# A change to a kernel

A Trainium2 kernel in Tile for eight cores. Each change is traced through the code before it is run; then its result is given, and at the end why.

## The inputs

From the reference program:

~~~python
D_MODEL = 1024
BATCH = 1
SEQ = 256
DEPTH = 2
GRID_W = 64
CTX_LEN = 256
HEAD_DIM = 64
RET_HEADS = 4
RET_DK = 64
RET_DV = 128
RET_CHUNK = 128
NA_HEADS = 8
NA_ROWS = 8
NA_COLS = 16
GQA_Q_HEADS = 8
GQA_KV_HEADS = 2
GQA_GROUP = GQA_Q_HEADS // GQA_KV_HEADS
Q_BLOCK = 128
D_FF = 4 * D_MODEL
ROPE_BASE = 10000.0
NORM_EPS = 1e-6
NEG_INF = -1e30
RET_QK_W = RET_HEADS * RET_DK
RET_V_W = RET_HEADS * RET_DV
NA_W = NA_HEADS * HEAD_DIM
GQA_Q_W = GQA_Q_HEADS * HEAD_DIM
GQA_KV_W = GQA_KV_HEADS * HEAD_DIM
SPLIT_SIZES = (RET_QK_W, RET_QK_W, RET_V_W, RET_V_W, NA_W, NA_W, NA_W,
               GQA_Q_W, GQA_KV_W, GQA_KV_W, D_MODEL, D_MODEL, D_MODEL)
SPLIT_POINTS = tuple(int(v) for v in np.cumsum(SPLIT_SIZES)[:-1])
IN_W = int(sum(SPLIT_SIZES))
kernel_name = "hybrid_retention_natten_gqa_dit_block"
_drawn_inputs = setup_float32
def setup_float32(seed: int = 0) -> dict:
    key = jax.random.key(0)
    ks = jax.random.split(key, 24)
    f32 = jnp.float32
    d = D_MODEL
    def nrm(k, shape, scale):
        return jax.random.normal(k, shape, f32) * scale
    decay_base = jnp.log(2.0 ** (5.0 + jnp.arange(RET_HEADS, dtype=f32)) - 1.0)
    return {
        "x": nrm(ks[0], (BATCH, SEQ, d), 1.0),
        "c": nrm(ks[1], (BATCH, d), 1.0),
        "ctx": nrm(ks[2], (BATCH, CTX_LEN, d), 1.0),
        "c_ctx": nrm(ks[3], (d,), 1.0),
        "w_mod": nrm(ks[4], (DEPTH, d, 6 * d), 0.5 * d ** -0.5),
        "b_mod": nrm(ks[5], (DEPTH, 6 * d), 0.02),
        "g_pre_mix": 1.0 + nrm(ks[6], (DEPTH, d), 0.1),
        "g_post_mix": 1.0 + nrm(ks[7], (DEPTH, d), 0.1),
        "g_pre_mlp": 1.0 + nrm(ks[8], (DEPTH, d), 0.1),
        "g_post_mlp": 1.0 + nrm(ks[9], (DEPTH, d), 0.1),
        "w_in": nrm(ks[10], (DEPTH, d, IN_W), d ** -0.5),
        "ret_decay_logit": decay_base + nrm(ks[11], (DEPTH, 2, RET_HEADS), 0.1),
        "na_rel_bias": nrm(ks[12], (DEPTH, NA_HEADS, 2 * NA_ROWS - 1, 2 * NA_COLS - 1), 0.1),
        "gqa_q_norm": 1.0 + nrm(ks[13], (DEPTH, HEAD_DIM), 0.1),
        "gqa_k_norm": 1.0 + nrm(ks[14], (DEPTH, HEAD_DIM), 0.1),
        "w_br_ret": nrm(ks[15], (DEPTH, RET_V_W, d), RET_V_W ** -0.5),
        "w_br_na": nrm(ks[16], (DEPTH, NA_W, d), NA_W ** -0.5),
        "w_br_gqa": nrm(ks[17], (DEPTH, GQA_Q_W, d), GQA_Q_W ** -0.5),
        "w_out": nrm(ks[18], (DEPTH, d, d), d ** -0.5),
        "w_mlp_in": nrm(ks[19], (DEPTH, d, D_FF), d ** -0.5),
        "w_mlp_out": nrm(ks[20], (DEPTH, D_FF, d), D_FF ** -0.5),
    }
def setup_float32(seed=0):
    import zlib
    import numpy as np
    out = dict(_drawn_inputs(seed))
    spreads = {}
    factors = {'na_rel_bias': 8.0, 'gqa_q_norm': 8.0, 'gqa_k_norm': 8.0}
    for name, (base, spread) in spreads.items():
        noise = np.random.default_rng([zlib.crc32(name.encode()), seed]).standard_normal(out[name].shape)
        drawn = base * np.exp(spread * noise) if base else spread * noise
        out[name] = __import__('jax').numpy.asarray(drawn.astype(out[name].dtype))
    for name, factor in factors.items():
        out[name] = (out[name] * factor).astype(out[name].dtype)
    return out
def setup_inputs():
    return {k: jnp.asarray(v).astype(jnp.bfloat16) for k, v in setup_float32(0).items()}
~~~

## The kernel

This version passes the check below. Parts that the changes do not touch are left out, as marked.

~~~python
import numpy as np
import ml_dtypes
import concourse.bass as bass
from concourse import mybir
BF = mybir.dt.bfloat16
F32 = mybir.dt.float32
FH = mybir.dt.float16
A = mybir.AluOpType
AF = mybir.ActivationFunctionType
AX = mybir.AxisListType
G8 = [list(range(8))]
ALL = ("core_a", "core_b", "hbm")
EPS = 1e-6
DEBUG = True
def input_shard_spec():
    return {
        "na_rel_bias": (None, ALL, None, None),
        "ret_decay_logit": (None, None, ("core_a", "core_b")),
        "w_mlp_in": (None, None, ALL),
        "w_mlp_out": (None, ALL, None),
    }
def _consts():
# ... lines 23 to 30 left out
    def tab(a):
        return a.reshape(2, 128, 64).transpose(1, 0, 2).reshape(128, -1)
# ... lines 33 to 46 left out
    ident = np.eye(128)
# ... lines 48 to 53 left out
    kind = np.zeros((8, 128, 2))
# ... lines 55 to 58 left out
def kernel(tc, ins, outs):
    nc = tc.nc
    C = {k: nc.inline_tensor(v, name="cst_" + k) for k, v in _consts().items()}
    pid = nc.sync.partition_id()
    nc.scalar.preload_act_table_set("natural_log_exp_and_others")
    def after(dmas, inst):
        for d in (dmas if isinstance(dmas, list) else [dmas]):
            tc.add_manual_dep(d.ins, inst.ins.name, mybir.DependencyInfo(mybir.DependencyClass.Sync, mybir.DependencyReason.DATA), reason="load order")
    def order(inst, prev):
        tc.add_manual_dep(inst.ins, prev.ins.name, mybir.DependencyInfo(mybir.DependencyClass.NoSync, mybir.DependencyReason.DATA), reason="issue order")
    chain = []
    def wl(d, depth=2):
        if len(chain) >= depth:
            after(d, chain[-depth])
        chain.append(d)
        return d
    out = outs[0]
    from contextlib import ExitStack
    with ExitStack() as es:
# ... lines 78 to 80 left out
        wk = es.enter_context(tc.sbuf_pool(name="wk", bufs=1))
        lp = es.enter_context(tc.sbuf_pool(name="lp", bufs=2))
        pp = es.enter_context(tc.psum_pool(name="pp", bufs=1))
        def sb(pool, shape, dt, name, tag=None, bufs=None):
            kw = {}
            if bufs:
                kw["bufs"] = bufs
            return pool.tile(shape, dt, name=name, tag=tag or name, **kw)
        def psS(name):
            return pp.tile([128, 512], F32, name=name, tag="PS", bufs=4)
        def psP(name):
            return pp.tile([128, 512], F32, name=name, tag="PS", bufs=4)
        def psT(name, dt=BF):
            return pp.tile([128, 8, 128], dt, name=name, tag="T", bufs=2)
        def warm(n, prev):
            w_ = psS("warm")
            for _ in range(n):
                o_ = nc.tensor.matmul(w_[:, 0:384], ident, idf[:].rearrange("p a b -> p (a b)"), start=True, stop=True)
                if prev is not None:
                    order(o_, prev)
                    prev = None
        def psO(name):
            return pp.tile([128, 512], F32, name=name, tag="O", bufs=2)
# ... lines 104 to 108 left out
        ident, flip, ones, identh = idf[:, 0, :], idf[:, 1, :], idf[:, 2, :], identh_[:]
        def load_wmod0(l, dep=None):
            w = sb(wp, [128, 8, 768], BF, f"wmod{l}", tag="wmod")
            v = ins["w_mod"][l].rearrange("(p k) n -> p k n", k=8)
            for h in range(2):
                d_ = wl(nc.sync.dma_start(out=w[:, 4 * h:4 * h + 4, 0:256], in_=v[:, 4 * h:4 * h + 4, bass.ds(pid * 256, 256)]), 3)
                if dep is not None:
                    after(d_, dep)
            return w
        def load_wmod1(l):
            w = wmod[l]
            v = ins["w_mod"][l].rearrange("(p k) n -> p k n", k=8)
            for h in range(4):
                wl(nc.sync.dma_start(out=w[:, 2 * h:2 * h + 2, 256:768], in_=v[:, 2 * h:2 * h + 2, bass.ds(pid * 512 + 2048, 512)]), 4)
        def load_vecs(l, eng):
            vr = sb(con, [80, 128], BF, f"vr{l}")
            eng.dma_start(out=vr[0:48], in_=ins["b_mod"][l].rearrange("(k p) -> k p", p=128))
            for n, nm in enumerate(("g_pre_mix", "g_post_mix", "g_pre_mlp", "g_post_mlp")):
                eng.dma_start(out=vr[48 + 8 * n:56 + 8 * n], in_=ins[nm][l].rearrange("(k p) -> k p", p=128))
            return vr
        H64 = lambda e: bass.ds(e, 64)
        def load_win(l, dep=None):
# ... lines 131 to 141 left out
            for n, e in enumerate(offs):
                if n == 3 and l == 0:
                    load_x(2)
                    load_x(3)
                    load_gz(0, nc.sync)
                    nc.sync.dma_start(out=rope[:].rearrange("p a b c -> p (a b c)"), in_=C["rope"][:, :])
                d_ = wl(nc.sync.dma_start(out=w[:, :, n * 64:n * 64 + 64], in_=v[:, :, H64(e)]), 4)
                if dep is not None:
                    after(d_, dep)
            def gates(dep=None):
                for n in range(3):
                    d_ = wl(nc.sync.dma_start(out=wg[:, :, n * 128:128 + n * 128], in_=v[:, :, bass.ds(pid * 128 + (o_g + n * 1024), 128)]), 3)
                    if dep is not None:
                        after(d_, dep)
            return (w, wg), gates
        def load_wbr(l):
            w = sb(wp, [128, 12, 1024], BF, f"wbr{l}", tag="wbr")
            for h in range(2):
                for lo, nm in ((0, "w_br_gqa"), (64, "w_br_na")):
                    wl(nc.sync.dma_start(out=w[lo:lo + 64, 4 * h:4 * h + 4], in_=ins[nm][l].rearrange("(r p) n -> p r n", p=64)[:, 4 * h:4 * h + 4]), 4)
            for h in range(2):
                wl(nc.sync.dma_start(out=w[64 * h:64 * h + 64, 8:12], in_=ins["w_br_ret"][l].rearrange("(r p) n -> p r n", p=64)[:, 4 * h:4 * h + 4]), 4)
            return w
        def load_wout(l):
            w = sb(wp, [128, 8, 1024], BF, f"wout{l}", tag="wout")
            v = ins["w_out"][l].rearrange("(k p) n -> p k n", p=128)
            for h in range(8):
                wl(nc.sync.dma_start(out=w[:, h], in_=v[:, h]), 4)
            return w
        def load_w1(l):
            w1 = sb(wp, [128, 8, 512], BF, f"w1_{l}", tag="w1")
            v = ins["w_mlp_in"][l].rearrange("(k p) n -> p k n", p=128)
            for h in range(4):
                wl(nc.sync.dma_start(out=w1[:, 2 * h:2 * h + 2], in_=v[:, 2 * h:2 * h + 2]), 4)
            return w1
        def load_w2(l):
            w2 = sb(wp, [128, 4, 1024], BF, f"w2_{l}", tag="w2")
            v = ins["w_mlp_out"][l].rearrange("(k p) n -> p k n", p=128)
            for h in range(4):
                wl(nc.sync.dma_start(out=w2[:, h], in_=v[:, h]), 4)
            return w2
        wmod = {0: load_wmod0(0)}
        xin = sb(wk, [128, 4, 1024], BF, "xin", tag="part")
        xt = [xin[:, t] for t in range(4)]
        def load_x(t):
            src = ins["x"] if t < 2 else ins["ctx"]
            wl(nc.sync.dma_start(out=xt[t], in_=src[0, (t % 2) * 128:(t % 2) * 128 + 128, :]), 8)
        load_x(0)
        nc.sync.dma_start(out=identh_[:], in_=C["idh"][:, :])
        load_x(1)
        nc.sync.dma_start(out=idf[:].rearrange("p a b -> p (a b)"), in_=C["idf"][:, :])
        vr = {0: load_vecs(0, nc.gpsimd)}
        rope = sb(con, [128, 2, 2, 64], F32, "rope")
        bias_raw, gains, zlg = {}, {}, {}
        def load_small(l):
            br = sb(con, [128, 2, 256], BF, f"braw{l}")
            for r in range(4):
                s_ = bass.AP(ins["na_rel_bias"], l * 465 + (7 - r) * 31 - 48, [[1, 64], [31, 4], [1, 64]])
                nc.sync.dma_start(out=br[(r % 2) * 64:(r % 2) * 64 + 64, r // 2, :].rearrange("p (i k) -> p i k", i=4), in_=s_)
            bias_raw[l] = br
        def load_gz(l, eng):
            gn = sb(con, [128, 2, 64], BF, f"gain{l}")
            for n, nm in enumerate(("gqa_k_norm", "gqa_q_norm")):
                eng.dma_start(out=gn[:, n], in_=bass.AP(ins[nm], l * 64, [[0, 128], [1, 64]]))
            gains[l] = gn
            z = sb(con, [128, 2], BF, f"z{l}")
            eng.dma_start(out=z[:], in_=bass.AP(ins["ret_decay_logit"], l * 2, [[0, 128], [1, 2]]))
            zlg[l] = z
# ... lines 210 to 217 left out
        def rsqrt(dst, src, n, b=None):
            nc.scalar.activation(dst, src, AF.Ln, bias=epsc[0:dst.shape[0]], scale=1.0 / n)
            if b is None:
                nc.scalar.activation(dst, dst, AF.Exp, scale=-0.5)
            else:
                nc.scalar.activation(dst, dst, AF.Exp, scale=-0.5, bias=b)
        def sigmoid_(dst, src, tmp, eng):
            nc.scalar.activation(tmp, src, AF.Exp, scale=-1.0)
            eng.tensor_scalar(tmp, tmp, 1e18, 1.0, op0=A.min, op1=A.add)
            nc.scalar.activation(tmp, tmp, AF.Ln)
            return nc.scalar.activation(dst, tmp, AF.Exp, scale=-1.0)
# ... lines 229 to 234 left out
        def ag(dst, src, pat, n=16, form="repeat", stream=None):
            with tc.collective(replica_groups=G8, shared_outs=[dst], sems=1) as cc:
                cc.remote_dma_broadcast_einops(dst, src, remote_sem=cc.sems[0], **{form: pat})
                cc.wait_inc(cc.sems[0], 16, acquire=[dst])
        mod = {}
        vTs = {}
        def mod_compute(l, parts, prev=None, defer=False):
            blocks = list(range(0 if 0 in parts else 2, 6 if 1 in parts else 2))
            nb = len(blocks)
            mp = (psO if defer else psP)(f"modps{l}{parts[0]}")
            for n, j in enumerate(blocks):
                for k in range(8):
                    o_ = nc.tensor.matmul(mp[:, 2 * n:2 * n + 2], wmod[l][:, k, j * 128:j * 128 + 128], silT[:, :, k], start=(k == 0), stop=(k == 7))
                    if prev is not None and n == 0 and k == 0:
                        order(o_, prev)
            mo = sb(con, [128, 2 * nb], F32, f"mo{l}{parts[0]}")
            cp = nc.vector.tensor_copy(mo[:], mp[:, 0:2 * nb])
            mg = sb(con, [128, 8, 2 * nb], F32, f"mg{l}{parts[0]}")
            if defer:
                return lambda dep: mod_finish(l, parts, mo, mg, dep)
            mod_finish(l, parts, mo, mg)
            return cp
        def mod_finish(l, parts, mo, mg, dep=None):
            ag(mg[:], mo[:], "R p c -> S p R c")
            if parts == (0,):
                mod_vt(l)
                fin.append(lambda: mod_apply(l, parts, mg))
            else:
                mod_apply(l, parts, mg, dep)
        def mod_vt(l):
            vp = psT(f"vps{l}")
            nc.tensor.transpose(vp[:, 0, 0:80], vr[l][:], ident[0:80, 0:80])
            vT = sb(con, [128, 80], F32, f"vT{l}")
            nc.vector.tensor_copy(vT[:], vp[:, 0, 0:80])
            vTs[l] = vT
# ... lines 270 to 305 left out
        wl(nc.sync.dma_start(out=dexp[:].rearrange("p a b -> p (a b)"), in_=C["dexp"][:, :]))
        kind = sb(con, [128, 2], F32, "kind")
# ... lines 308 to 313 left out
        wbr = {0: load_wbr(0)}
        wout = {0: load_wout(0)}
# ... lines 316 to 319 left out
        hT0 = sb(wk, [128, 8, 512], FH, "hT0", tag="hT", bufs=2)
# ... lines 321 to 325 left out
        def startup_ops(op):
# ... lines 327 to 330 left out
            for t in range(4):
                est = (5.6, 6.9, 11.0, 11.8)[t]
                X = {}
                def f_sq(t=t):
                    if t % 2 == 0:
                        nc.scalar.activation(junk[:], xt[t], AF.Square, accum_out=xs[:, t:t + 1])
                    else:
                        nc.vector.scalar_tensor_tensor(junk2[:], xt[t], 1.0, xt[t], op0=A.mult, op1=A.mult, accum_out=xs[:, t:t + 1])
                def f_xh(t=t, X=X):
                    X["h"] = sb(lp, [128, 1024], FH, f"xh{t}", tag="xh")
                    nc.vector.tensor_scalar(X["h"][:], xt[t], xr[:, t:t + 1], None, op0=A.mult)
                def f_T(t=t, X=X):
                    X["p"] = psT(f"xtp{t}", FH)
                    for k in range(8):
                        nc.tensor.transpose(X["p"][:, k, :], X["h"][:, k * 128:k * 128 + 128], identh)
                def f_cp(t=t, X=X):
                    (nc.vector.tensor_copy if t % 2 == 0 else nc.scalar.copy)(xT[:, :, t * 128:t * 128 + 128], X["p"][:])
                sq = op("A" if t % 2 == 0 else "V", 1.05 if t % 2 == 0 else 1.14, f_sq, est=est)
                r = op("A", 0.42, lambda t=t: rsqrt(xr[:, t:t + 1], xs[:, t:t + 1], 1024), [sq])
                h = op("V", 0.4, f_xh, [r], alloc=("xh", f"xh{t}"))
                T_ = op("P", 0.86, f_T, [h], alloc=("T", f"xtp{t}"), free=[f"xh{t}"])
                xc[t] = op("V" if t % 2 == 0 else "A", 0.6 if t % 2 == 0 else 0.91, f_cp, [T_], free=[f"xtp{t}"])
            for kd in range(2):
                for k in range(8):
                    e = "A" if k in ((2, 5, 7) if kd == 0 else (3, 7)) else ("G" if kd == 1 and k in (2, 5) else "V")
                    def f_h(k=k, kd=kd, e=e):
                        o_ = hT0[:, k, kd * 256:kd * 256 + 256]
                        i_ = xT[:, k, kd * 256:kd * 256 + 256]
                        Ak, Bk = mod[0, 0][:, 8 + k, kd:kd + 1], mod[0, 0][:, k, kd:kd + 1]
                        if e == "A":
                            nc.scalar.activation(o_, i_, AF.Identity, bias=Bk, scale=Ak)
                        else:
                            (nc.gpsimd if e == "G" else nc.vector).tensor_scalar(o_, i_, Ak, Bk, op0=A.mult, op1=A.add)
                    hops[kd, k] = op(e, {"A": 0.5, "V": 0.26, "G": 0.53}[e], f_h, [mo, xc[2 * kd], xc[2 * kd + 1]])
                    hops[kd, k].boost = 10.0 if kd == 0 else 0.0
            return hops
        xres = sb(wk, [128, 8, 64], F32, "xres0")
        def residual0(prev):
            idk = sb(wk, [64, 2, 64], BF, "idk")
            for kd in range(2):
                o_ = nc.vector.tensor_scalar(idk[:, kd], ident[0:64, 0:64], kind[0:64, kd:kd + 1], None, op0=A.mult)
                order(o_, prev)
            tp = psP("xotp")
            tv = tp[:].rearrange("p (k t) -> p k t", k=8)
            for k in range(8):
                for kd in range(2):
                    o_ = nc.tensor.matmul(tv[:, k, :], xo[:, kd, k * 128:k * 128 + 128], idk[:, kd], start=(kd == 0), stop=(kd == 1))
                    if k == 0 and kd == 0:
                        order(o_, prev)
            nc.scalar.copy(xres[:], tv)
        def post_norm(zps, n, G, xr_, nm):
            sq = sb(wk, [128, 8, n], BF, f"sq{nm}", tag="sq")
            nc.scalar.activation(sq[:], zps, AF.Square)
            t_ = sb(wk, [128, 8, n], F32, f"pt{nm}", tag="pt")
            nc.vector.tensor_tensor(out=t_[:], in0=zps, in1=G.unsqueeze(2).broadcast_to([128, 8, n]), op=A.mult)
            sp = psO(f"ssq{nm}")
            for k in range(8):
                nc.tensor.matmul(sp[:, 0:n], ones, sq[:, k, :], start=(k == 0), stop=(k == 7))
            rs = sb(wk, [128, n], F32, f"rs{nm}", tag="rs")
            rsqrt(rs[:], sp[:, 0:n], 1024)
            xn = sb(wk, [128, 8, n], F32, f"xn{nm}", tag="xn", bufs=2)
            for h in range(2):
                hs = slice(4 * h, 4 * h + 4)
                nc.vector.tensor_tensor(out=t_[:, hs], in0=t_[:, hs], in1=rs[:].unsqueeze(1).broadcast_to([128, 4, n]), op=A.mult)
                nc.vector.tensor_tensor(out=xn[:, hs], in0=t_[:, hs], in1=xr_[:, hs], op=A.add)
            return xn
        def pre_norm(xn, n, Am, Bm, nm):
            sq = sb(wk, [128, 8, n], BF, f"sq2{nm}", tag="sq")
            t_ = sb(wk, [128, 8, n], F32, f"pt2{nm}", tag="pt")
            sp = psO(f"ssq2{nm}")
            for h in range(2):
                hs = slice(4 * h, 4 * h + 4)
                nc.scalar.activation(sq[:, hs], xn[:, hs], AF.Square)
                nc.vector.tensor_tensor(out=t_[:, hs], in0=xn[:, hs], in1=Am[:, hs].unsqueeze(2).broadcast_to([128, 4, n]), op=A.mult)
                for k in range(4 * h, 4 * h + 4):
                    pn_last = nc.tensor.matmul(sp[:, 0:n], ones, sq[:, k, :], start=(k == 0), stop=(k == 7))
            warm(14, pn_last)
            rs = sb(wk, [128, n], F32, f"rs2{nm}", tag="rs")
            rsqrt(rs[:], sp[:, 0:n], 1024)
# ... lines 410 to 415 left out
        def ag2(dst, src, pat, halves, form="repeat"):
            with tc.collective(replica_groups=G8, shared_outs=[dst[:]], sems=halves[0]) as cc:
                for h in range(halves[0]):
                    cc.remote_dma_broadcast_einops(halves[1](dst, h), halves[2](src, h), remote_sem=cc.sems[h], **{form: pat})
                for h in range(halves[0]):
                    cc.wait_inc(cc.sems[h], 16, acquire=[halves[1](dst, h)])
        def layer(l, hT, xres):
            last = l == 1
            ntq = 2 if last else 4
            NT = ntq * 128
# ... lines 426 to 430 left out
            def proj(o, t, k, w, **kw):
                if l == 0:
                    return nc.tensor.matmul(o, hT[:, k, t * 128:t * 128 + 128], w, **kw)
                else:
                    for hf in range(2):
                        r = nc.tensor.matmul(o[hf * 64:hf * 64 + 64], hT[:, 2 * t + hf, k, :], w, **kw)
                    return r
# ... lines 438 to 450 left out
            LIM = {"PS": 4, "T": 2, "O": 2, "Pm": 3, "PTs": 3, "tk": 3, "t1": 2, "Wt": 2, "gt": 2, "yr": 2, "xh": 2}
            def op(eng, dur, fn, deps=(), alloc=None, free=(), est=0.0):
                o = Item()
                o.eng, o.dur, o.fn, o.deps, o.alloc, o.free, o.est = eng, dur, fn, [d for d in deps if d is not None], alloc, list(free), est
                o.succ, o.start, o.i, o.boost = [], None, len(ops), 0.0
                for d in o.deps:
                    d.succ.append(o)
                ops.append(o)
                return o
            CC = 0.00051
            hops = startup_ops(op) if l == 0 else {}
            hdep = lambda t: [hops[t // 2, k] for k in range(8)] if l == 0 else []
            PJ = {(t, a): Item() for t in range(4) for a in range(2)}
            E_A, E_B, E_Q, E_G, E_D, E_M = (9.5, 13.7, 16.8, 23.0, 20.5, 28.0) if l == 0 else (0.0,) * 6
            def proj_ops(t, a, mms):
# ... lines 466 to 468 left out
                def f_st():
                    st[0] = sb(lp, [128, 1], F32, f"st{l}{t}{a}", tag="st", bufs=3)
                    jk = sb(lp, [128, 64], F32, f"jk{l}{t}{a}", tag="jk")
                    nc.scalar.activation(jk[:], it.pj[:, 0:64], AF.Square, accum_out=st[0][:])
                def f_rs():
                    rstd[0] = sb(lp, [128, 1], F32, f"rst{l}{t}{a}", tag="rst", bufs=3)
                    rsqrt(rstd[0][:], st[0][:], 64, ln8[:] if a else None)
                def f_tk():
                    it.tk = sb(lp, [128, 3, 64], FH, f"tk{l}{t}{a}", tag="tk", bufs=3)
                    nc.scalar.activation(it.tk[:, 2, :], it.pj[:, 128:192], AF.Copy, scale=0.125 if a else 1.0)
                def f_tu():
                    it.t1 = sb(lp, [128, 2, 64], F32, f"t1{l}{t}{a}", tag="t1")
                    it.u = sb(lp, [128, 2, 64], F32, f"u{l}{t}{a}", tag="u")
                    x4 = it.pj[:, 0:128].rearrange("p (g d) -> p g d", g=2)
                    nc.vector.tensor_tensor(out=it.t1[:], in0=x4, in1=rt[:, 0, t, a], op=A.mult)
                    nc.vector.tensor_tensor(out=it.u[:], in0=x4, in1=rt[:, 1, t, a], op=A.mult)
                def f_w():
                    it.w = sb(lp, [128, 2, 64], F32, f"w{l}{t}{a}", tag="w")
                    sv = lambda T: T[:].rearrange("p g (x s f) -> p (g x) s f", s=2, f=16)
                    for s in range(2):
                        nc.vector.tensor_tensor(out=sv(it.w)[:, :, s, :], in0=sv(it.t1)[:, :, s, :], in1=sv(it.u)[:, :, 1 - s, :], op=A.add)
                def f_k0():
                    if t < 2:
                        nc.vector.tensor_scalar(it.tk[:, 0, :], it.w[:, 0, :], rstd[0][:], None, op0=A.mult)
                    else:
                        nc.vector.scalar_tensor_tensor(it.tk[:, 0, :], it.pj[:, 0:64], rstd[0][:], gains[l][:, a, :], op0=A.mult, op1=A.mult)
                def f_k1():
                    nc.vector.tensor_copy(it.tk[:, 1, :], it.w[:, 1, :] if t < 2 else it.pj[:, 64:128])
                def f_tr():
                    it.tp = psT(f"qkT{l}{t}{a}", FH)
                    nc.tensor.transpose(it.tp[:, 0, :], it.tk[:, 0:2, :].rearrange("p a b -> p (a b)"), identh)
                    nc.tensor.transpose(it.tp[0:64, 1, :], it.tk[:, 2, :], identh)
                tok = slice(t * 128, t * 128 + 128)
                def f_cp():
                    nc.vector.tensor_copy(pT[:, a, tok], it.tp[:, 0, :])
                def f_cn():
                    nc.scalar.copy(nT[:, a, tok], it.tp[0:64, 1, :])
# ... lines 506 to 527 left out
                op("V", 0.0, None, [it.cp, it.cn], free=[f"qkT{t}{a}"])
            def mm_fn(it, t, a, ks, c0, c1, first):
                def f():
                    if first:
                        it.pj = psP(f"pj{l}{t}{a}")
                    off = 0 if a == 0 else 448
                    for k in ks:
                        proj(it.pj[:, c0:c1], t, k, W[:, k, off + c0:off + c1], start=(k == 0), stop=(k == 7))
                return f
# ... lines 537 to 564 left out
            dtmp = sb(wk, [128, 512], F32, f"dtmp{l}", tag="acc")
            dtm2 = sb(wk, [128, 512], F32, f"dtm2{l}", tag="tm")
            D = sb(wk, [128, 2, 2, 256], F32, f"D{l}", tag="D")
            Df = D[:].rearrange("p a b c -> p a (b c)")
            def d1():
                nc.vector.tensor_scalar(za[:], zlg[l][:], -1.0, None, op0=A.mult)
                nc.vector.tensor_tensor(out=za[:], in0=za[:], in1=zlg[l][:], op=A.max)
            def d2():
                nc.scalar.activation(zt[:], za[:], AF.Exp, scale=-1.0)
                nc.scalar.activation(lg[:], zt[:], AF.Ln, bias=onec[:])
            def d3():
                nc.vector.tensor_scalar(za[:], zlg[l][:], 0.0, None, op0=A.min)
                nc.vector.tensor_tensor(out=lg[:], in0=za[:], in1=lg[:], op=A.subtract)
            def d4():
                nc.vector.tensor_scalar(dtmp[:], dexp[:, 0], lg[:, 0:1], None, op0=A.mult)
                nc.vector.scalar_tensor_tensor(dtmp[:], dexp[:, 1], lg[:, 1:2], dtmp[:], op0=A.mult, op1=A.add)
# ... lines 581 to 590 left out
            SG = {}
# ... lines 592 to 594 left out
                i2 = op("V", 0.14, lambda sl=sl: nc.vector.tensor_scalar(rtmp[:, sl], rtmp[:, sl], 1e18, 1.0, op0=A.min, op1=A.add), [i1])
# ... lines 596 to 599 left out
            yT0 = sb(wk, [64, 512], BF, f"yT0{l}", tag="yT0")
# ... lines 601 to 612 left out
                def scores():
                    it.S = psS(f"S{l}{t}{b}")
                    nc.tensor.matmul(it.S[:, 0:nk], qT, kT, start=True, stop=not wb)
                    if wb:
                        nc.tensor.matmul(it.S[:, 0:256], flip, b8[:, t], start=False, stop=True)
                def maxi():
                    it.mx = sb(lp, [128, 1], F32, f"mx{l}{t}{b}", tag="mx", bufs=4)
                    nc.vector.reduce_max(it.mx[:], it.S[:, 0:nk], axis=AX.X, negate=True)
                def expo():
                    it.P = sb(lp, [128, 512], FH, f"Pm{l}{t}{b}", tag="Pm", bufs=3)
                    it.rs = sb(lp, [128, 1], F32, f"rsum{l}{t}{b}", tag="rsum", bufs=4)
                    nc.scalar.activation(it.P[:, 0:nk], it.S[:, 0:nk], AF.Exp, bias=it.mx[:], accum_out=it.rs[:])
                def norm():
                    nc.vector.reciprocal(it.rs[:], it.rs[:])
                    nc.vector.tensor_scalar(it.P[:, 0:nk], it.P[:, 0:nk], it.rs[:], None, op0=A.mult)
                def transp():
                    it.T = psT(f"PT{l}{t}{b}", FH)
                    for kt in range(n4):
                        nc.tensor.transpose(it.T[:, kt, :], it.P[:, kt * 128:kt * 128 + 128], identh)
                def tcopy():
                    it.PT = sb(lp, [128, 4, 128], FH, f"PTs{l}{t}{b}", tag="PTs", bufs=3)
                    if b == 1:
                        nc.vector.tensor_copy(it.PT[:, 0:n4], it.T[:, 0:n4])
                    else:
                        nc.scalar.copy(it.PT[:, 0:n4], it.T[:, 0:n4])
                def pv():
                    if b == 2:
                        Ot[t] = psO(f"O{l}{t}")
                    o = Ot[t][0:64, 0:128] if b == 2 else Ot[t][64:128, 0:128]
                    for kt in range(n4):
                        nc.tensor.matmul(o, vt[:, kt + k0 // 128, vc:vc + 64], it.PT[:, kt, :], start=(kt == 0), stop=(kt == n4 - 1))
# ... lines 644 to 655 left out
                    op("V", 0.2, lambda: nc.vector.tensor_copy(yT12[:, qs], Ot[t][:, 0:128]), [a7], free=[f"O{t}"])
            B8 = {t: op("V", 0.21, lambda t=t: nc.vector.tensor_tensor(out=b8[:, t], in0=bias_raw[l][:, t], in1=mask[:], op=A.add), est=22.0 if l == 0 else 0.0) for t in range(2)}
# ... lines 658 to 660 left out
            def retention(qk):
                R = Item()
                kts = range(0 if qk == 0 else 2, 4)
                R.S = {}
                def rscores(kp):
                    R.S[kp] = psS(f"RS{l}{qk}{kp}")
                    for j in range(2):
                        kt = kp * 2 + j
                        nc.tensor.matmul(R.S[kp][:, j * 256:j * 256 + 256], pT[64:128, 0, kt * 128:kt * 128 + 128], pT[64:128, 1, qk * 256:qk * 256 + 256], start=True, stop=True)
                def rmult(kp, first):
                    if first:
                        R.W = sb(lp, [128, 4, 256], BF, f"Wt{l}{qk}", tag="Wt")
                    dd = Df[:, 1] if (qk == 0 and kp == 1) else Df[:, 0]
                    nc.vector.tensor_tensor(out=R.W[:, 2 * kp:2 * kp + 2].rearrange("p a b -> p (a b)"), in0=R.S[kp][:], in1=dd, op=A.mult)
                def rpv():
                    R.O = psO(f"RO{l}{qk}")
                    for t2 in range(2):
                        for kt in kts:
                            nc.tensor.matmul(R.O[:, t2 * 128:t2 * 128 + 128], R.W[:, kt, t2 * 128:t2 * 128 + 128], vt[:, kt, 128:256], start=(kt == kts[0]), stop=(kt == 3))
                def rsq():
                    R.so = sb(lp, [128, 2], F32, f"so{l}{qk}", tag="so")
                    for t2 in range(2):
                        jk2 = sb(lp, [128, 128], F32, f"jk2{l}{qk}{t2}", tag="jk2")
                        nc.scalar.activation(jk2[:], R.O[:, t2 * 128:t2 * 128 + 128], AF.Square, accum_out=R.so[:, t2:t2 + 1])
                def rrs():
                    R.ro = sb(lp, [128, 2], F32, f"ro{l}{qk}", tag="ro")
                    rsqrt(R.ro[:], R.so[:], 128)
                def rgate():
                    R.yr = sb(lp, [128, 2, 64], BF, f"yr{l}{qk}", tag="yr")
                    for t2 in range(2):
                        nc.vector.scalar_tensor_tensor(R.yr[:, t2], R.O[:, t2 * 128:t2 * 128 + 64], R.ro[:, t2:t2 + 1], rsg[:, qk * 2 + t2, :], op0=A.mult, op1=A.mult)
                def rT():
                    R.tp = psT(f"yrT{l}{qk}")
                    for t2 in range(2):
                        nc.tensor.transpose(R.tp[0:64, t2, :], R.yr[:, t2, :], ident)
                def rcopy():
                    nc.scalar.copy(yT0[:, qk * 256:qk * 256 + 256], R.tp[0:64, 0:2, :].rearrange("p a b -> p (a b)"))
# ... lines 698 to 710 left out
            def gate(b):
                g = Item()
                fz = NT / 512
                def gmm(k0):
                    if k0 == 0:
                        g.p = psP(f"gp{l}{b}")
                    for k in range(k0, k0 + 2):
                        g.last = nc.tensor.matmul(g.p[:, 0:NT], Wg[:, k, b * 128:128 + b * 128], hmv(k, NT), start=(k == 0), stop=(k == 7))
                def g1():
                    g.t = sb(lp, [128, 512], F32, f"gt{l}{b}", tag="gt")
                    nc.scalar.activation(g.t[:, 0:NT], g.p[:, 0:NT], AF.Exp, scale=-1.0)
                pr = None
                for k0 in range(0, 8, 2):
                    pr = op("P", 2 * NT * CC, lambda k0=k0: gmm(k0), [pr] + (hdep(0) + hdep(2) if k0 == 0 else []), alloc=("PS", f"gp{b}") if k0 == 0 else None, est=E_G)
                fz = NT / 512
                i1 = op("A", 0.05 + 0.43 * fz, g1, [pr], alloc=("gt", f"gt{b}"), free=[f"gp{b}"])
                i2 = op("V", 0.05 + 0.29 * fz, lambda: nc.vector.tensor_scalar(g.t[:, 0:NT], g.t[:, 0:NT], 1e18, 1.0, op0=A.min, op1=A.add), [i1])
                i3 = op("A", 0.09 + 0.43 * fz, lambda: nc.scalar.activation(g.t[:, 0:NT], g.t[:, 0:NT], AF.Ln), [i2])
                i4 = op("A", 0.09 + 0.43 * fz, lambda: nc.scalar.activation(sig[:, b, 0:NT], g.t[:, 0:NT], AF.Exp, scale=-1.0), [i3], free=[f"gt{b}"])
                i4.boost = 2.0
                return g
            G = {b: gate(b) for b in (2, 1, 0)}
            mf = []
            if l == 0:
                mo_ = op("P", 1.0, lambda: mf.append(mod_compute(0, (1,), defer=True)), alloc=("O", "modps"), est=E_M)
                op("V", 0.1, None, [mo_], free=["modps"])
            def lat(d, o):
                return 0.22 if d.eng == "P" and o.eng != "P" else (0.0 if d.eng == "P" else (0.06 if d.eng == o.eng else 0.13))
            for o in reversed(ops):
                o.tail = 60.0 if l == 0 and o is mo_ else o.dur + o.boost + max([lat(o, x) + x.tail for x in o.succ], default=0.0)
            free_t = {e: 0.0 for e in "PAVG"}
            used, holder = {k: [] for k in LIM}, {}
            releases = []
            todo, T = set(ops), 0.0
            while todo:
                nxt = None
                for key, te in list(releases):
                    if te <= T + 1e-9:
                        releases.remove((key, te))
                        used[holder.pop(key)].remove(key)
                started = False
                for e in "PAVG":
# ... lines 753 to 755 left out
                    for o in todo:
                        if o.eng != e or any(d.start is None for d in o.deps):
                            continue
                        r = max([o.est] + [d.start + d.dur + lat(d, o) for d in o.deps])
                        if r > T + 1e-9:
                            nxt = r if nxt is None else min(nxt, r)
                            continue
                        if o.alloc and len(used[o.alloc[0]]) >= LIM[o.alloc[0]]:
                            continue
                        if best is None or (o.tail, -o.i) > (best.tail, -best.i):
                            best = o
                    if best is not None:
# ... lines 768 to 776 left out
                if started:
                    continue
                cand = [x for x in free_t.values() if x > T + 1e-9] + [te for _, te in releases] + ([nxt] if nxt is not None else [])
                assert cand, ("stuck", l, [(o.eng, o.i) for o in todo][:10], used)
                T = min(cand)
# ... lines 782 to 784 left out
            EN = mybir.EngineType
            with tc.manual_schedule(engines={EN.PE, EN.Activation, EN.DVE}):
                for o in sorted(ops, key=lambda o: (o.start, o.i)):
                    if o.fn is not None:
                        n0 = nc.get_next_instruction_name()[2:] if DEBUG else 0
                        o.fn()
                        if DEBUG:
                            dbg.append(f"{getattr(o.fn, '__name__', '').replace('<lambda>', 'L')}:{o.i}{o.alloc[1] if o.alloc else ''},{o.eng},{o.start:.2f},{o.dur:.2f},{n0},{nc.get_next_instruction_name()[2:]}")
                nt = NT // 8
                zp = psS(f"zp{l}")
                mark = nc.tensor.matmul(zp[:, 0:8 * nt], zrow[:, 0:128], zrow[:, 0:1].broadcast_to([1, 8 * nt]), start=True, stop=False)
            if DEBUG:
                print("OPS", l, " ".join(dbg))
            class R:
                last = mark
            if l == 0:
                mf[0](R.last)
                residual0(R.last)
            if l == 1:
                w12[1] = (load_w1(1), load_w2(1))
            y12 = sb(wk, [128, 8, nt], BF, f"y12{l}", tag="y12")
            y0 = sb(wk, [128, 8, nt], BF, f"y0{l}", tag="sq")
            sx = sb(wk, [128, 3, 8, nt], BF, f"sx{l}", tag="sx")
            tok_ = lambda v: v.rearrange("p (s t) -> p s t", t=nt)
            with tc.collective(replica_groups=G8, shared_outs=[y12[:], y0[:], sx[:]], sems=3) as cc:
                for b in (2, 1, 0):
                    cc.remote_dma_broadcast_einops(sx[:, b], tok_(sig[:, b, 0:NT]), remote_sem=cc.sems[2], rearrange="R p S t -> S p R t")
                cc.remote_dma_broadcast_einops(y12[:], tok_(yT12[:, 0:NT]), remote_sem=cc.sems[1], rearrange="R p S t -> S p R t")
                for h in range(2):
                    cc.remote_dma_broadcast_einops(y0[64 * h:64 * h + 64], tok_(yT0[:, 0:NT]), remote_sem=cc.sems[0], rearrange="R p S t -> S p R t")
                cc.wait_inc(cc.sems[2], 48, acquire=[sx[:]])
                cc.wait_inc(cc.sems[1], 16, acquire=[y12[:]])
                cc.wait_inc(cc.sems[0], 32, acquire=[y0[:]])
            warm(6, R.last)
            yx = sb(wk, [128, 8, nt], BF, f"yx{l}", tag="yx")
            acc = sb(wk, [128, 8, nt], F32, f"acc{l}", tag="acc")
            tm = sb(wk, [128, 8, nt], F32, f"tm{l}", tag="tm")
            bv = {b: psP(f"bp{l}{b}")[:, 0:8 * nt].rearrange("p (m t) -> p m t", t=nt) for b in (2, 1, 0)}
            bv[3] = psO(f"bp{l}3")[:, 0:8 * nt].rearrange("p (m t) -> p m t", t=nt)
            wb = wbr[l]
            lo, hi = slice(0, 64), slice(64, 128)
            first_br = None
            for m in range(8):
                mc = slice(m * 128, m * 128 + 128)
                for r in range(8):
                    for b, ps in ((2, lo), (1, hi)):
                        i_ = nc.tensor.matmul(bv[b][:, m], wb[ps, r, mc], y12[ps, r, :], start=(r == 0), stop=(r == 7))
                        first_br = first_br or i_
            nc.vector.tensor_tensor(out=acc[:], in0=bv[2], in1=sx[:, 2], op=A.mult)
            nc.vector.tensor_tensor(out=tm[:], in0=bv[1], in1=sx[:, 1], op=A.mult)
            nc.vector.tensor_tensor(out=acc[:], in0=acc[:], in1=tm[:], op=A.add)
            for m in range(8):
                mc = slice(m * 128, m * 128 + 128)
                for r in range(4):
                    for h, ps in ((0, lo), (1, hi)):
                        nc.tensor.matmul(bv[3 * h][:, m], wb[ps, 8 + r, mc], y0[ps, 4 * h + r, :], start=(r == 0), stop=(r == 3))
                if m % 4 == 3:
                    hs = slice(m - 3, m + 1)
                    nc.vector.tensor_copy(tm[:, hs], bv[3][:, hs])
                    nc.vector.tensor_tensor(out=tm[:, hs], in0=bv[0][:, hs], in1=tm[:, hs], op=A.add)
                    nc.vector.tensor_tensor(out=tm[:, hs], in0=tm[:, hs], in1=sx[:, 0, hs], op=A.mult)
                    nc.vector.tensor_tensor(out=yx[:, hs], in0=acc[:, hs], in1=tm[:, hs], op=A.add)
            if l == 0:
                wmod[1] = load_wmod0(1, first_br)
                load_wmod1(1)
            zv = zp[:, 0:8 * nt].rearrange("p (m t) -> p m t", t=nt)
            for kh in range(2):
              for m in range(8):
                for k in range(4 * kh, 4 * kh + 4):
                    i_ = nc.tensor.matmul(zv[:, m, :], wout[l][:, k, m * 128:m * 128 + 128], yx[:, k, :], start=False, stop=(m == 7 and k == 7))
                    if l == 0 and m == 0 and k == 0:
                        win[1], win1_gates = load_win(1, i_)
            if l == 0:
                msv = lambda v: mod[0, 1, "own"][:, 8 * v - 16:8 * v - 8]
            else:
                msv = lambda v: mod[1, 1][:, 8 * v - 16:8 * v - 8, 0]
            xn = post_norm(zv, nt, msv(2), xres, f"a{l}")
            ho = pre_norm(xn, nt, msv(4), msv(3), f"a{l}")
            h2 = sb(wk, [128, 8, 8, nt], FH, f"h2{l}", tag="hT", bufs=2)
            nh = 2 - l
            kh = 8 // nh
            ag2(h2, ho, "R p k t -> S p R k t", (nh, lambda x, h: x[:, :, kh * h:kh * h + kh, :], lambda x, h: x[:, kh * h:kh * h + kh, :]))
            w1, w2 = w12[l]
            uT = sb(wk, [128, 4, 512], BF, f"uT{l}", tag="uT")
            ups = [psP(f"up{l}{m}") for m in range(4)]
            first = None
            for hh in range(nh):
                for m in range(4):
                    for k in range(kh * hh, kh * hh + kh):
                        i_ = nc.tensor.matmul(ups[m][:, 0:NT], w1[:, k, m * 128:m * 128 + 128], h2[:, :, k, :], start=(k == 0), stop=(k == 7))
                        first = first or i_
            if l == 0:
                win1_gates(first)
                wbr[1] = load_wbr(1)
                wout[1] = load_wout(1)
            for m in range(4):
                up = ups[m]
                ru = sb(lp, [128, 512], BF, f"ru{l}{m}", tag="ru")
                nc.scalar.activation(ru[:, 0:NT], up[:, 0:NT], AF.Relu)
                nc.vector.tensor_tensor(out=uT[:, m, 0:NT], in0=ru[:, 0:NT], in1=ru[:, 0:NT], op=A.mult)
            if l == 0:
                mod_compute(1, (0, 1))
            part = sb(wk, [128, 8, 8, nt], BF, f"part{l}", tag="part")
            for m in range(8):
                mp = psP(f"mp{l}{m}")
                for k in range(4):
                    nc.tensor.matmul(mp[:, 0:NT], w2[:, k, m * 128:m * 128 + 128], uT[:, k, 0:NT], start=(k == 0), stop=(k == 3))
                src = mp[:, 0:NT].rearrange("p (s t) -> p s t", t=nt)
                if m % 2:
                    nc.vector.tensor_copy(part[:, :, m, :], src)
                else:
                    nc.scalar.copy(part[:, :, m, :], src)
            rv = sb(wk, [128, 8, 8, nt], BF, f"rv{l}", tag="rv")
            ag2(rv, part, "R p S m t -> S p R m t", (nh, lambda x, h: x[:, :, kh * h:kh * h + kh, :], lambda x, h: x[:, :, kh * h:kh * h + kh, :]), form="rearrange")
            zp2 = psS(f"zq{l}")
            for hh in range(nh):
                for r in range(8):
                    nc.tensor.matmul(zp2[:, hh * kh * nt:(hh * kh + kh) * nt], ident, rv[:, r, hh * kh:hh * kh + kh].rearrange("p m t -> p (m t)"), start=(r == 0), stop=(r == 7))
            zv2 = zp2[:, 0:8 * nt].rearrange("p (m t) -> p m t", t=nt)
            return post_norm(zv2, nt, msv(5), xn, f"b{l}")
        x1 = layer(0, hT0, xres)
        m1l = mod[1, 0, "own"]
# ... lines 907 to 909 left out
        x1b = sb(wk, [128, 8, 64], BF, "x1b")
# ... lines 911 to 918 left out
        tp = psT("otp")
# ... lines 920 to 924 left out
        with tc.collective(replica_groups=G8, shared_outs=[og[:]], sems=1) as cc:
            for i in range(2):
                cc.remote_dma_broadcast_einops(og[:, i, :], xo2[i::2, :], remote_sem=cc.sems[0], repeat="R p f -> S (R p) f")
            cc.wait_inc(cc.sems[0], 32, acquire=[og[:]])
        nc.sync.dma_start(out=out[0].rearrange("(p i) f -> p i f", i=2), in_=og[:])
~~~

## The check

Each version is built for the chip and then run in the instruction-level simulator with its race detector on. The run must end, and the outputs must be finite and agree with the reference within bounds. A version can fail by a data race, a semaphore race, a deadlock, NaN or inf, wrong values, a read of memory that it has not written, or a refusal by the build. The simulator fills memory that was never written with NaN and refuses most reads of bytes that still belong to an earlier tile. Tile gives a tile its slot at its first write; tiles of one tag take their slots in the order in which the code first writes them, while other ready work may be reordered; a deadlock over slots is found when the kernel is built.

## Change 1, to the kernel above

~~~diff
--- before.py
+++ after.py
@@ -365,18 +365,19 @@
                     hops[kd, k].boost = 10.0 if kd == 0 else 0.0
             return hops
         xres = sb(wk, [128, 8, 64], F32, "xres0")
+        idk = sb(wk, [64, 2, 64], BF, "idk")
+        def make_idk():
+            for kd in range(2):
+                nc.vector.tensor_scalar(idk[:, kd], ident[0:64, 0:64], kind[0:64, kd:kd + 1], None, op0=A.mult)
         def residual0(prev):
-            idk = sb(wk, [64, 2, 64], BF, "idk")
-            for kd in range(2):
-                o_ = nc.vector.tensor_scalar(idk[:, kd], ident[0:64, 0:64], kind[0:64, kd:kd + 1], None, op0=A.mult)
-                order(o_, prev)
-            tp = psP("xotp")
+            tp = psO("xotp")
             tv = tp[:].rearrange("p (k t) -> p k t", k=8)
             for k in range(8):
                 for kd in range(2):
                     o_ = nc.tensor.matmul(tv[:, k, :], xo[:, kd, k * 128:k * 128 + 128], idk[:, kd], start=(kd == 0), stop=(kd == 1))
-                    if k == 0 and kd == 0:
+                    if prev is not None:
                         order(o_, prev)
+                        prev = None
             nc.scalar.copy(xres[:], tv)
         def post_norm(zps, n, G, xr_, nm):
             sq = sb(wk, [128, 8, n], BF, f"sq{nm}", tag="sq")
@@ -734,6 +735,7 @@
             if l == 0:
                 mo_ = op("P", 1.0, lambda: mf.append(mod_compute(0, (1,), defer=True)), alloc=("O", "modps"), est=E_M)
                 op("V", 0.1, None, [mo_], free=["modps"])
+                op("V", 0.3, make_idk, est=E_M)
             def lat(d, o):
                 return 0.22 if d.eng == "P" and o.eng != "P" else (0.0 if d.eng == "P" else (0.06 if d.eng == o.eng else 0.13))
             for o in reversed(ops):
@@ -798,9 +800,10 @@
             class R:
                 last = mark
             if l == 0:
+                residual0(R.last)
                 mf[0](R.last)
-                residual0(R.last)
             if l == 1:
+                wout[1] = load_wout(1)
                 w12[1] = (load_w1(1), load_w2(1))
             y12 = sb(wk, [128, 8, nt], BF, f"y12{l}", tag="y12")
             y0 = sb(wk, [128, 8, nt], BF, f"y0{l}", tag="sq")
@@ -815,12 +818,12 @@
                 cc.wait_inc(cc.sems[2], 48, acquire=[sx[:]])
                 cc.wait_inc(cc.sems[1], 16, acquire=[y12[:]])
                 cc.wait_inc(cc.sems[0], 32, acquire=[y0[:]])
-            warm(6, R.last)
+            warm(3, R.last)
             yx = sb(wk, [128, 8, nt], BF, f"yx{l}", tag="yx")
             acc = sb(wk, [128, 8, nt], F32, f"acc{l}", tag="acc")
             tm = sb(wk, [128, 8, nt], F32, f"tm{l}", tag="tm")
-            bv = {b: psP(f"bp{l}{b}")[:, 0:8 * nt].rearrange("p (m t) -> p m t", t=nt) for b in (2, 1, 0)}
-            bv[3] = psO(f"bp{l}3")[:, 0:8 * nt].rearrange("p (m t) -> p m t", t=nt)
+            bv = {b: psP(f"bp{l}{b}")[:, 0:8 * nt].rearrange("p (m t) -> p m t", t=nt) for b in (2, 1)}
+            bp0 = [psP(f"bp{l}0"), psO(f"bp{l}3")]
             wb = wbr[l]
             lo, hi = slice(0, 64), slice(64, 128)
             first_br = None
@@ -830,20 +833,23 @@
                     for b, ps in ((2, lo), (1, hi)):
                         i_ = nc.tensor.matmul(bv[b][:, m], wb[ps, r, mc], y12[ps, r, :], start=(r == 0), stop=(r == 7))
                         first_br = first_br or i_
-            nc.vector.tensor_tensor(out=acc[:], in0=bv[2], in1=sx[:, 2], op=A.mult)
-            nc.vector.tensor_tensor(out=tm[:], in0=bv[1], in1=sx[:, 1], op=A.mult)
-            nc.vector.tensor_tensor(out=acc[:], in0=acc[:], in1=tm[:], op=A.add)
-            for m in range(8):
-                mc = slice(m * 128, m * 128 + 128)
-                for r in range(4):
-                    for h, ps in ((0, lo), (1, hi)):
-                        nc.tensor.matmul(bv[3 * h][:, m], wb[ps, 8 + r, mc], y0[ps, 4 * h + r, :], start=(r == 0), stop=(r == 3))
                 if m % 4 == 3:
                     hs = slice(m - 3, m + 1)
-                    nc.vector.tensor_copy(tm[:, hs], bv[3][:, hs])
-                    nc.vector.tensor_tensor(out=tm[:, hs], in0=bv[0][:, hs], in1=tm[:, hs], op=A.add)
-                    nc.vector.tensor_tensor(out=tm[:, hs], in0=tm[:, hs], in1=sx[:, 0, hs], op=A.mult)
-                    nc.vector.tensor_tensor(out=yx[:, hs], in0=acc[:, hs], in1=tm[:, hs], op=A.add)
+                    nc.vector.tensor_tensor(out=acc[:, hs], in0=bv[2][:, hs], in1=sx[:, 2, hs], op=A.mult)
+                    nc.vector.tensor_tensor(out=tm[:, hs], in0=bv[1][:, hs], in1=sx[:, 1, hs], op=A.mult)
+                    nc.gpsimd.tensor_tensor(out=acc[:, hs], in0=acc[:, hs], in1=tm[:, hs], op=A.add)
+            b0 = [bp0[h][:, 0:4 * nt].rearrange("p (m t) -> p m t", t=nt) for h in range(2)]
+            t0 = sb(wk, [128, 8, nt], F32, f"t0{l}", tag="pt")
+            for j in range(12):
+                for r in range(4):
+                    for m, h, ps in ((j, 0, lo), (j - 4, 1, hi)):
+                        if 0 <= m < 8:
+                            nc.tensor.matmul(b0[m // 4][:, m % 4], wb[ps, 8 + r, m * 128:m * 128 + 128], y0[ps, 4 * h + r, :], start=(h == 0 and m % 4 == 0 and r == 0), stop=(h == 1 and m % 4 == 3 and r == 3))
+                if j in (7, 11):
+                    hf = (j - 7) // 4
+                    hs = slice(4 * hf, 4 * hf + 4)
+                    nc.vector.tensor_tensor(out=t0[:, hs], in0=b0[hf], in1=sx[:, 0, hs], op=A.mult)
+                    nc.vector.tensor_tensor(out=yx[:, hs], in0=acc[:, hs], in1=t0[:, hs], op=A.add)
             if l == 0:
                 wmod[1] = load_wmod0(1, first_br)
                 load_wmod1(1)
@@ -872,11 +878,9 @@
                 for m in range(4):
                     for k in range(kh * hh, kh * hh + kh):
                         i_ = nc.tensor.matmul(ups[m][:, 0:NT], w1[:, k, m * 128:m * 128 + 128], h2[:, :, k, :], start=(k == 0), stop=(k == 7))
-                        first = first or i_
-            if l == 0:
-                win1_gates(first)
-                wbr[1] = load_wbr(1)
-                wout[1] = load_wout(1)
+                        if hh == 1 and m == 0 and k == kh:
+                            win1_gates(i_)
+                            wbr[1] = load_wbr(1)
             for m in range(4):
                 up = ups[m]
                 ru = sb(lp, [128, 512], BF, f"ru{l}{m}", tag="ru")
~~~

### Trace

1. The diff, hunk by hunk.
 - `idk` and a new `make_idk` move out of `residual0`. The tile is in `wk`, [64, 2, 64] bf16.
 - `xotp` moves from tag PS to tag O, and its `order` call is made once.
 - A new op, `op("V", 0.3, make_idk, est=E_M)`, joins the list for l == 0.
 - `residual0` now runs before `mf[0]`. `wout[1]` is loaded in layer 1.
 - `warm` drops from 6 to 3. `bv` keeps b = 2, 1, and `bp0` holds two banks (PS and O).
 - The branch products for 2 and 1 are read per half, and the `acc` add goes to GpSimd.
 - The retention branch sums both `h` halves in one bank per four m. `t0` takes tag "pt".
 - `win1_gates` and `load_wbr(1)` move into the MLP matmul loop.

2. `idk`: who writes it before the read? `make_idk` writes `idk[:, 0]` and `idk[:, 1]` on VectorE from `ident` and `kind`. It runs inside `for o in sorted(ops, ...)`, and `residual0(R.last)` comes after that loop. `startup_ops(op)` precedes, and `make_idk` is defined before `layer(0, ...)`. The op has no deps, alloc or free, so the list scheduler may start it once T reaches 28.0. Could `kind` be unready? Its tile is created at `kind = sb(con, [128, 2], F32, "kind")`, before the layer. Its load is in a left-out part, but the earlier code read the same tile under the same name. Tile tracks the dependency, so a late load only stalls VectorE. Every load printed around it precedes all layer compute.

3. The `order` calls: `prev` is a parameter, used once and set to None, so the first matmul is ordered after `mark`. Both are on TensorE in program order, so no cycle forms.

4. Tag O slots (two). In the op list the O tiles are modps, O{t} and RO. Each has its reader in that list; modps is read by `cp = nc.vector.tensor_copy(mo[:], mp[:, 0:2 * nb])`. After the list: `xotp`, read by `nc.scalar.copy(xres[:], tv)`; then `bp{l}3`, read at j == 11; then `ssq`. At most two are live, and each release depends only on instructions earlier in the code.

5. Tag PS slots (four). `zp` is held from `mark` until `post_norm`. Then come `warm`, `bp2`, `bp1`, `bp0`: five tiles for four slots. The slot `bp0` needs can be the one of `warm`, which has only matmul writers, all earlier on TensorE. The former version had `xotp` as well, so pressure falls. The four `up` tiles come after `zp` has been read by `post_norm`, since `h2` depends on `xn`. No deadlock arises.

6. Does moving `residual0` before `mf[0]` leave something unwritten? `residual0` reads `xo`, `idk`, `ident`; `mf[0]` runs `mod_finish`, which reads `mo`. Neither reads the other's result on the printed lines. `mod_apply` is left out.

7. Branches 2 and 1. With m = 0..3 done, VectorE reads `bv[2][:, 0:4]` while the m = 4 matmuls target the same bank. Is that a bank collision? Both accesses name the same PSUM tile and the builder serializes same-bank pairs of two engines within a tensor. The m = 4 matmul has start=True, which, as the Trainium skill's PSUM page says, clears bits of the bank and not data; the groups m = 0..3 are complete, so their sums stay. Lo writes go to `bp2` and hi writes to `bp1`, so the row tiles have different banks.

8. The GpSimd add: `acc[:, hs]` and `tm[:, hs]` are SBUF fp32, out is SBUF fp32, so no PSUM operand reaches GpSimd. `tm` half 1 is disjoint from half 0. The reader of `acc` is the VectorE `yx` line, a cross-engine dependency that Tile covers. If the collective's wait sits on the GpSimd queue, the add already needs `sx`, so it waits for nothing later.

9. The retention accumulation. `b0[m // 4][:, m % 4]` gets r = 0..3 from lo (h = 0) and then r = 0..3 from hi (h = 1).
 - j = 0, r = 0: m = 0, h = 0, start=True clears bank 0 and writes columns 0..nt-1. r = 1..3 add.
 - j = 1, r = 0: m = 1, start=False; the bits of these columns are clear, so it overwrites; r = 1..3 add.
 - j = 4, r = 0: m = 4, h = 0 starts bank 1; m = 0, h = 1 adds onto bank 0, whose bits are set.
 - j = 7, r = 3: m = 7, h = 0 in bank 1; m = 3, h = 1 has stop=True in bank 0.
 - j = 8..11: only h = 1, m = 4..7, in bank 1; the stop is at j = 11, r = 3.
 No start falls in a bank after another group has begun there. Each bank holds 4·nt = 256 columns for l = 0 and 128 for l = 1, within 512. Reads come at j = 7 (bank 0 complete) and j = 11 (bank 1 complete).

10. Can lo and hi matmuls, different row tiles, write one bank at once? The Trainium skill's PSUM page says such writes collide and queue order is not enough. For j = 4..7 lo writes bank 1 while hi writes bank 0. At the turn j = 3 to 4 the sequence is lo/bank 0 (m = 3), lo/bank 1 (m = 4), hi/bank 0 (m = 0). The second lo matmul occupies the same rows as the first, so it streams after it, and the hi one starts no earlier than the second lo one, matmuls starting and completing in program order. At j = 7 to 8: lo/bank 1 (m = 7), hi/bank 0 (m = 3), hi/bank 1 (m = 4). The last shares rows with the hi matmul before it, which starts after the lo one and is of equal length. So the overlap pairs touch different banks; the lag of four is what separates them. How strictly the simulator judges the two turns is not visible.

11. Values: formerly `(bv0 + bv3) * sx0 + acc`; now `b0 * sx0 + acc`, with the same weights `wb[ps, 8 + r, ...]` and `y0[ps, 4 * h + r]`. VectorE takes one PSUM input, `b0[hf]`, and SBUF `sx`, which is legal.

12. `t0` in tag "pt" has the shape of `pt`. It is first written before `post_norm`'s `t_` in the same layer, and its last reader is the `yx` line, upstream of `post_norm`. In layer 1 the previous `pt` readers are in code that precedes the layer. No cycle, no growth in space.

13. Moved loads: for l = 0, nh = 2 and kh = 4, so hh == 1, m == 0, k == 4 occurs exactly once. For l = 1, nh = 1 and hh never reaches 1, so `win1_gates` is not called there. `wbr[1]` waits for the `wbr[0]` readers, which precede. `wout[1]` is assigned at the start of the l == 1 tail, before `wout[l][:, k, ...]` reads it; its slot's readers were in layer 0. The removed `first` is not read anywhere printed.

14. Weighing: no line yields a certain fault. The riskiest access is the hi-row accumulation into a bank that lo rows have just written. It is closed by `for m, h, ps in ((j, 0, lo), (j - 4, 1, hi))`, which keeps concurrent row tiles in different banks. A small risk remains of a PSUM conflict at the two turns. The forecast is a pass.

Verdict before the run: it passes the check (chance of passing: 83 in 100).

### Result

The version failed with a data race.

~~~text
concourse.bass_interp.WorkerRaceCondition: Worker process crashed during simulation: 1 (exit code 1), 2 (exit code 1), 3 (exit code 1), 4 (exit code 1), 5 (exit code 1), 6 (exit code 1), 7 (exit code 1), 8 (exit code 1)
Worker 1 raised bass_rust.PsumBankConflict: PSUM bank conflict (core 0): PE WRITE(bp00_1527) and the earlier PE WRITE(bp00_1527) both use PSUM bank 3, partitions 0-31, and nothing orders them: the earlier instruction is PE instruction #922 and engine PE is only synchronized with PE instructions through #762. PSUM collision: two Tensor Engine matmuls from different row tiles (stationary operands at SBUF partitions 0 and 64, tiling mode 64x128) write the same PSUM bank quadrant (partitions 0-127 and 0-127) without ordering. The PE array runs different row tiles of one tiling mode concurrently; o [cut]
Prior Instruction I-1679 :  PE Matmult out=[dt.float32@bp00_1527_set+192:[[512, 128], [1, 64]]] in=[dt.bfloat16@y00_1505_set+192:[[512, 64], [1, 64]], dt.bfloat16@wbr0_221_set+11648:[[12288, 64], [1, 128]]] start_tensor_calc=False stop_tensor_calc=False tile_size=(64, 128) tile_position=(0, 0) ldweights=False  layer=timed_kernel
Current Instruction I-1681 :  PE Matmult out=[dt.float32@bp00_1527_set:[[512, 128], [1, 64]]] in=[dt.bfloat16@y00_1505_set+33024:[[512, 64], [1, 64]], dt.bfloat16@wbr0_221_set+794624:[[12288, 64], [1, 128]]] start_tensor_calc=False stop_tensor_calc=False tile_size=(64, 128) tile_position=(64, 0) ldweights=False  layer=timed_kernel
Prior Instruction Traceback:
File "kernel.py", line 909, in kernel
x1 = layer(0, hT0, xres)
File "kernel.py", line 847, in layer
nc.tensor.matmul(b0[m // 4][:, m % 4], wb[ps, 8 + r, m * 128:m * 128 + 128], y0[ps, 4 * h + r, :], start=(h == 0 and m % 4 == 0 and r == 0), stop=(h == 1 and m % 4 == 3 and r == 3))
~~~

## Trying a fix

The prior write is `m = 3`, `h = 0`, `r = 3`: output +192, weights 11·1024 + 384 = 11648, partition 0. The current one is `m = 0`, `h = 1`, `r = 0`: output +0, weights 64·12288 + 8192 = 794624, partition 64. Both write `bp00`, bank 3. Only `m = 4`, `h = 0`, `r = 0` stands between them: the turn from `j = 3` to `j = 4` in step 10. That is queue order, and the lagged loop supplies nothing more; the turn at 7 to 8 has the same slip in the other bank. The message is cut after the tiling rule. The repair must remove the second row tile from the bank or order it. Moving the upper half of `y0` to slots 0 to 3 lets one 128-row matmul sum both halves, keeping the single sum and drain. Branches 2 and 1 already have separate banks.

~~~diff
--- before.py
+++ after.py
@@ -841,11 +841,10 @@
             b0 = [bp0[h][:, 0:4 * nt].rearrange("p (m t) -> p m t", t=nt) for h in range(2)]
             t0 = sb(wk, [128, 8, nt], F32, f"t0{l}", tag="pt")
-            for j in range(12):
+            nc.vector.tensor_copy(y0[hi, 0:4, :], y0[hi, 4:8, :])
+            for m in range(8):
                 for r in range(4):
-                    for m, h, ps in ((j, 0, lo), (j - 4, 1, hi)):
-                        if 0 <= m < 8:
-                            nc.tensor.matmul(b0[m // 4][:, m % 4], wb[ps, 8 + r, m * 128:m * 128 + 128], y0[ps, 4 * h + r, :], start=(h == 0 and m % 4 == 0 and r == 0), stop=(h == 1 and m % 4 == 3 and r == 3))
-                if j in (7, 11):
-                    hf = (j - 7) // 4
+                    nc.tensor.matmul(b0[m // 4][:, m % 4], wb[:, 8 + r, m * 128:m * 128 + 128], y0[:, r, :], start=(r == 0), stop=(r == 3))
+                if m % 4 == 3:
+                    hf = m // 4
                     hs = slice(4 * hf, 4 * hf + 4)
                     nc.vector.tensor_tensor(out=t0[:, hs], in0=b0[hf], in1=sx[:, 0, hs], op=A.mult)
~~~

Partitions 64 to 127 of weight slot 8 + r pair with sender 4 + r, which the copy puts into slot r, so the 128-row product equals the old two. No 64-row tile writes either bank of this sum. The copy waits for all 32 counts, its source and destination slots are disjoint, and no tile is added. The remaining risk is the local write into a received buffer, and any fault in the moved loads or the GpSimd add that the stop hid. A pass is likelier. Chance of passing: 83 in 100.

The patched version passed the check.

The run confirms that with one 128-row matmul per `m` and `r` no bank conflict is reported, and that the moved loads and the GpSimd add pass with it. The failing run had reported only the turn at 3 to 4; that the turn at 7 to 8 had the same fault is read from the loop. The version was not run on a chip. The patch cures the fault and adds no wait between matmuls. It gives up the lag of four and the pairing of low and high row tiles, and adds a VectorE copy that they must wait for. No other printed place needs mending.

## Why change 1 failed

The rule comes from the message and the Trainium skill's PSUM page: different row tiles of one tiling mode run concurrently, may not write one bank at once, and software must synchronise them. Tile adds nothing beyond queue order between these two TensorE writes to one tile, so the lag of four counted for nothing. Before the change, `bv[3 * h]` gave each row tile its own bank.

Whether the two writes would meet on a chip is not shown by these runs: one low-row matmul lies between the pair, and the detector reports a missing order, not a measured overlap.

The trace in hindsight. Step 10 visited the very pair, "At the turn j = 3 to 4", and dismissed it. Its premise that row tiles need synchronisation was right; its closing claim, that "the lag of four is what separates them", took start and completion order in a queue as that synchronisation. A same-row matmul in between is not a wait, and the printed loop has none, since both sides are TensorE. The removed lines joined the two banks on VectorE by `tensor_copy(tm[:, hs], bv[3][:, hs])` and an add. The patched version needs no such join, because both halves of the sum lie on one 128-row matmul.

Step 14 repeats the error by citing the `for m, h, ps` line as the protection. The bit arithmetic of step 9 holds, but it does not bear on row tiles. Two side remarks are off without touching the result: in step 6 the new `residual0` no longer reads `ident`, which `make_idk` now reads; and the case in step 8 does not arise, since `wait_inc` by default holds no engine, while later uses of the acquired buffers wait. Had the waits sat on the GpSimd queue, the one for `y0`, which the add does not need, could have held it.

To carry over. When a change makes matmuls of different row tiles of one tiling mode, here with stationary operands at partitions 0 and 64, write the same quadrants of one PSUM bank, look for an actual wait or an explicit drain between the row tiles; a staggered loop is neither. Separate banks or a single 128-row matmul avoid the question.
